# A change to a kernel

A Trainium2 kernel in Tile. Each change is traced through the code before it is run; then its result is given, and at the end why.

## The inputs

From the reference program:

~~~python
D_MODEL = 2048
BATCH = 1
SEQ = 256
DEPTH = 2
EPS = 1e-6
POOL_WINDOWS = (2, 4, 8, 16)
POOL_GROUPS = len(POOL_WINDOWS)
POOL_WIDTH = D_MODEL // 2
POOL_GC = POOL_WIDTH // POOL_GROUPS
DSA_HEADS = 16
DSA_HEAD_DIM = 64
DSA_WIDTH = DSA_HEADS * DSA_HEAD_DIM
IDX_HEADS = 16
IDX_DIM = 64
DSA_MAX_TOPK = 256
Q_BLOCK = 128
SWA_Q_HEADS = 32
SWA_KV_HEADS = 4
SWA_HEAD_DIM = 64
SWA_WIDTH = SWA_Q_HEADS * SWA_HEAD_DIM
WINDOW = 128
NUM_BUCKETS = 32
MAX_DISTANCE = 1024
BIAS_HEADS = 32
EVEN_SPLITS = (POOL_WIDTH, POOL_WIDTH,
               DSA_WIDTH, DSA_HEAD_DIM, DSA_HEAD_DIM,
               DSA_WIDTH,
               IDX_HEADS * IDX_DIM, IDX_DIM, IDX_HEADS)
EVEN_IN = sum(EVEN_SPLITS)
EVEN_OUT_IN = POOL_WIDTH + DSA_WIDTH
ODD_SPLITS = (SWA_WIDTH, SWA_KV_HEADS * SWA_HEAD_DIM, SWA_KV_HEADS * SWA_HEAD_DIM, SWA_WIDTH)
ODD_IN = sum(ODD_SPLITS)
DEPTH_2 = 1
N_HEADS = 8
HEAD_DIM = 128
ATTN_W = N_HEADS * HEAD_DIM
MOBA_BLOCK = 256
MOBA_TOPK = 3
LRU_CONV = 4
def setup_inputs(seed=0):
    out = dict(first_inputs(seed))
    for name, value in second_inputs(seed + 1).items():
        if name != "x":
            out[name + "_2"] = value
    return out
def setup_inputs(seed=0):
    import zlib
    import numpy as np
    out = dict(_drawn_inputs(seed))
    spreads = {}
    factors = {'even_norm': 2.721,
     'even_pool_scale': 5.976,
     'even_q_gain': 8.0,
     'even_k_gain': 8.0,
     'odd_norm': 8.0,
     'odd_q_gain': 8.0,
     'odd_k_gain': 8.0,
     'odd_sinks': 8.775,
     'norm_mix_g_2': 12.13,
     'gate_b_2': 30.915,
     'rel_table_2': 200.0,
     'lru_ba_2': 200.0,
     'lru_bx_2': 200.0,
     'norm_mlp_g_2': 110.139,
     'final_g_2': 21.78,
     'lru_conv_b_2': 64.0,
     'lru_lambda_2': 26.472,
     'w_attn_o_2': 7.786,
     'lru_conv_w_2': 8.0,
     'lru_wa_2': 8.0,
     'lru_wx_2': 8.0,
     'w_lru_o_2': 8.0}
    for name, (base, spread) in spreads.items():
        noise = np.random.default_rng([zlib.crc32(name.encode()), seed]).standard_normal(out[name].shape)
        drawn = base * np.exp(spread * noise) if base else spread * noise
        out[name] = jnp.asarray(drawn.astype(out[name].dtype))
    for name, factor in factors.items():
        out[name] = (out[name] * factor).astype(out[name].dtype)
    return out
~~~

## The kernel

This version passes the check below. Parts that the changes do not touch are left out, as marked.

~~~python
import math
from collections import deque
import concourse.bass as bass
import concourse.tile as tile
from concourse import mybir
F32 = mybir.dt.float32
F32R = mybir.dt.float32r
AF = mybir.ActivationFunctionType
ALU = mybir.AluOpType
AX = mybir.AxisListType
PSUM = bass.MemoryType.PSUM
DRAM = bass.MemoryType.DRAM
# ... lines 13 to 28 left out
UNITS = [
    ("w_pk", 2, 8 * 208), ("w_iq", 8, 2048), ("w_dq", 8, 2048), ("w_dg", 8, 2048),
    ("w_pi", 8, 2048), ("w_pw", 1, 2048), ("w_pg", 8, 2048), ("w_eo", 16, 2048),
    ("w_kv", 4, 2048), ("w_oq", 16, 2048), ("w_og", 16, 2048), ("w_oo", 16, 2048),
    ("w_mv", 8, 2048), ("w_mk", 8, 2048), ("w_mq", 8, 2048), ("w_xr", 8, 2048),
    ("w_gr", 8, 2048), ("w_lr", 1, 2048), ("w_sb", 8, 2048), ("w_sc", 8, 2048),
    ("w_sx", 8, 2048), ("w_g", 48, 2048), ("w_ao", 8, 2048), ("w_lo", 8, 2048),
    ("w_so", 8, 2048), ("w_mo", 16, 2048), ("w_up", 64, 2048), ("w_dn", 64, 2048),
]
# ... lines 38 to 44 stand in the diff
        self.plan = []
        self.bg = deque()
        self.later = []
        self.tickno = 0
        self.flags = set()
        self.D = {}
    def slot(self, shape=(128, 4, 256), dt=F32, name="s"):
        return self.p_slot.tile(list(shape), dt, tag="g4", name=name)
    def wk(self, shape, name="w"):
        return self.p_wk.tile(list(shape), F32, tag="wk", name=name)
    def sm(self, shape, name="m"):
        return self.p_sm.tile(list(shape), F32, tag="sm", name=name)
    def vec(self, name, c0=0, n=None):
        o, c = VCOLS[name]
        return self.V[:, o + c0:o + c0 + (n if n is not None else c)]
    def bank(self, shape, tag="g", name="pg"):
        return self.p_ps[tag].tile(list(shape), F32, tag=tag, name=name)
    def at(self, ticks, fn):
        self.later.append((self.tickno + ticks, fn))
    def tick(self):
# ... lines 65 to 69 left out
        if self.bg:
            try:
                next(self.bg[0])
            except StopIteration:
                self.bg.popleft()
                self.tick_bg()
    def tick_bg(self):
        if self.bg:
            try:
                next(self.bg[0])
            except StopIteration:
                self.bg.popleft()
# ... lines 82 to 87 stand in the diff
            assert n < 400, flag
    def wait(self, flag):
        while flag not in self.flags:
            yield
    def build_stream(self):
        self.units = []
        for op in self.plan:
            for u in op["units"]:
                self.units.append(u)
# ... lines 97 to 103 stand in the diff
            cols = dict((n, c) for n, _, c in UNITS)[name]
            t = self.p_raw.tile([128, 2048], F32, tag="raw", name="raw")
# ... lines 106 to 129 stand in the diff
            if op.get("pre"):
                op["pre"]()
            nh = 2 * len(op["units"])
# ... lines 133 to 142 stand in the diff
        nu = len(units)
        def half(j, hi, lo):
# ... lines 145 to 151 stand in the diff
            for m in range(4):
                o = st["b"][m // 2][:, m % 2, :]
                ms = slice(m * 128, m * 128 + 128)
                for kl in range(2):
                    kc = 2 * hh + kl
                    first = j == 0 and kl == 0 and m % 2 == 0
                    end = last and kl == 1
                    nc.tensor.matmul(o, hv[:, kl, ms], xh[:, kc, :], start=first, stop=False,
                                     skip_group_check=True)
                    nc.tensor.matmul(o, hv[:, kl, ms], xl[:, kc, :], start=False, stop=False,
                                     skip_group_check=True)
                    nc.tensor.matmul(o, lv[:, kl, ms], xh[:, kc, :], start=False, stop=end,
                                     skip_group_check=True)
        self.plan.append(dict(units=units, half=half, evac=lambda: evac(st["b"]), pre=pre))
    def op_a(self, units, kper, width, xs, evac):
        nc = self.nc
        st = {}
        nh = 2 * len(units)
        def half(j, hi, lo):
            if j == 0:
                st["b"] = [self.bank([128, 512]) for _ in range(2)]
            hv = hi.rearrange("p (k n) -> p k n", k=kper)
            lv = lo.rearrange("p (k n) -> p k n", k=kper)
            for b in range(2):
                o = st["b"][b][:, :width]
# ... lines 177 to 183 stand in the diff
                    nc.tensor.matmul(o, xh[:, c % 4, bs], lv[:, kl, :], start=False, stop=False)
                    nc.tensor.matmul(o, xl[:, c % 4, bs], hv[:, kl, :], start=False, stop=end)
        self.plan.append(dict(units=units, half=half, evac=lambda: evac(st["b"])))
    def split(self, src, hi, lo):
        self.nc.scalar.activation(out=hi, in_=src, func=AF.Copy)
        self.nc.vector.tensor_tensor(out=lo, in0=src, in1=hi, op=ALU.subtract)
    def prep(self, key, j, xt, gname):
# ... lines 191 to 197 left out
        else:
            hi = self.slot(dt=F32R, name="xh")
            lo = self.slot(dt=F32R, name="xl")
# ... lines 201 to 219 left out
    def rchain(self, key):
        nc = self.nc
        N = self.D[key]
        a1, R = N["a1"], N["R"]
        ps = self.bank([128, 258], "o")
        nc.tensor.matmul(ps[:, 0:256], self.ones, a1, start=True, stop=True, skip_group_check=True)
        for b in range(2):
            nc.tensor.matmul(ps[:, 256 + b:257 + b], a1[:, 128 * b:128 * b + 128],
                             self.ones[:, 0:1], start=False, stop=True, skip_group_check=True)
        v = self.p_sm.tile([128, 258], F32, tag="Rv", name="Rv", bufs=1)
        nc.vector.tensor_scalar(out=v, in0=ps, scalar1=1.0 / DM, scalar2=EPS,
                                op0=ALU.mult, op1=ALU.add)
        nc.vector.reciprocal(out=v, in_=v)
        nc.scalar.activation(out=R, in_=v, func=AF.Sqrt)
    def rb2(self, key):
        return self.D[key]["rb"].unsqueeze(1).to_broadcast([128, 2, 256])
    def ev_r(self, key, banks, dst):
        for i in range(2):
            self.nc.vector.tensor_tensor(out=dst[:, 2 * i:2 * i + 2, :], in0=banks[i],
                                         in1=self.rb2(key), op=ALU.mult)
    def silu2(self, key, banks, dst):
        nc = self.nc
        t = self.slot(name="st")
        self.ev_r(key, banks, t)
        th = self.slot(name="th")
        nc.scalar.activation(out=th, in_=t, func=AF.Tanh, scale=0.5)
        nc.vector.scalar_tensor_tensor(out=dst, in0=th, scalar=1.0, in1=t, op0=ALU.add, op1=ALU.mult)
    def resid(self, banks, xt):
        for i in range(2):
            self.nc.vector.tensor_tensor(out=xt[:, 2 * i:2 * i + 2, :], in0=banks[i],
                                         in1=xt[:, 2 * i:2 * i + 2, :], op=ALU.add)
    def op_resid(self, wname, xs, key, gname, units_of=None):
        for j in range(4):
            def ev(banks, j=j):
                self.resid(banks, self.x[j])
                self.prep(key, j, self.x[j], gname)
                if j == 3:
# ... lines 257 to 276 stand in the diff
            d2 = self.p_dram.tile([128, n * 384], F32, name=f"bt{i}b", tag=f"bt{i}b")
# ... lines 278 to 287 stand in the diff
    def attn(self, nh, tab, smm, scal, pv, pvout, sink=None, sel=None, gate=None, per=8, done=None):
        nc = self.nc
        tiles = []
        step = per // 4
        for g in range(nh // per):
            for a in range(per // 4):
                h0 = g * per + a
                tiles += [(g, 0, h0, 4), (g, 1, h0, 2), (g, 1, h0 + 2 * step, 2)]
        n = len(tiles)
        st = {}
        PT = {}
        bias = {}
        counts = {}
        pvq = deque()
        def load(i):
# ... lines 303 to 346 stand in the diff
                i0 += k if b else 0
                if sel is not None:
                    bm = self.wk([128, k, nk], "bm")
                    nc.gpsimd.tensor_tensor(out=bm, in0=bsl,
# ... lines 351 to 381 stand in the diff
            yield
        while pvq:
            _, g3, b3 = pvq.popleft()
            yield from self.pv_go(g3, b3, PT, per, pv, pvout)
            yield
        if done:
            self.flags.add(done)
# ... lines 389 to 403 left out
    def gated_out(self, key, sgates, flag):
        nc = self.nc
        def pvout(o, g, b):
            yield from self.wait(flag(g))
# ... lines 408 to 413 left out
    def put_split(self, key, g, b, t):
        Y = self.D.setdefault(key, {})
# ... lines 416 to 418 left out
        hi, lo = Y[g]
        self.split(t, hi[:, :, bs], lo[:, :, bs])
    def norm_k(self, src, nh, dst_off=0):
# ... lines 422 to 428 left out
        nc.vector.reciprocal(out=ss[:, :nh], in_=ss[:, :nh])
# ... lines 430 to 452 left out
    def plan_even(self):
        nc, D = self.nc, self.D
        xs = self.xs("n0")
# ... lines 456 to 488 left out
        for j in range(2):
            def ev(banks, j=j):
                t = self.slot(name="iq")
                self.ev_r("n0", banks, t)
                D["iq"].append(t)
                if j == 1:
                    self.bg.append(self.idx())
# ... lines 496 to 498 left out
        for j in range(2):
            def ev(banks, j=j):
                t = self.slot(name="dq")
                self.ev_r("n0", banks, t)
                D["dq"].append(t)
                self.at(1, self.norm_q(t, D["ers"], 4 * j))
                if j == 1:
# ... lines 506 to 523 stand in the diff
            hv = hi.rearrange("p (k n) -> p k n", k=4)
            lv = lo.rearrange("p (k n) -> p k n", k=4)
            st["b"] = [self.bank([128, 2, 256]) for _ in range(2)]
            for gl in range(2):
                g = 2 * hh + gl
                xh, xl = D["pp"][g // 2]
                for m in range(2):
                    o = st["b"][gl][:, m, :]
                    ms = slice(m * 128, m * 128 + 128)
# ... lines 533 to 546 left out
        self.plan.append(dict(units=[("w_pw", 0)], half=half))
        D["ey"] = {}
        for j in range(2):
            def ev(banks, j=j):
                t = self.slot(name="psg")
                self.silu2("n0", banks, t)
                y = self.slot(name="pyy")
                nc.vector.scalar_tensor_tensor(out=y, in0=t, scalar=0.5, in1=D["py"][j],
                                               op0=ALU.mult, op1=ALU.mult)
                hi, lo = self.slot(dt=F32R, name="yh"), self.slot(dt=F32R, name="yl")
# ... lines 557 to 564 stand in the diff
        nc, D = self.nc, self.D
        a = self.slot(name="pa")
        self.ev_r("n0", banks, a)
        w4 = self.slot(name="pw")
        for gl in range(2):
            g = 2 * j + gl
            w = (2, 4, 8, 16)[g]
            src = a[:, 2 * gl:2 * gl + 2, :]
# ... lines 573 to 590 left out
        hi, lo = self.slot(dt=F32R, name="pph"), self.slot(dt=F32R, name="ppl")
        self.split(w4, hi, lo)
        D["pp"].append((hi, lo))
    def idx(self):
        nc, D = self.nc, self.D
        im = self.cst[:, C_IM:C_IM + 256]
        at = self.slot((128, 384), name="acc")
        acc = [at[:, 0:128], at[:, 128:384]]
# ... lines 599 to 605 stand in the diff
                h = h0 + 2 * i
# ... lines 607 to 614 stand in the diff
                    h = h0 + 2 * i
                    a = 64 * (h % 2)
                    nc.tensor.matmul(ps[:, i, :],
# ... lines 618 to 628 stand in the diff
                m8 = self.sm([128, 8], "m8")
                nc.vector.max(out=m8, in_=acc[b])
                nc.vector.match_replace(out=acc[b], in_to_replace=m8, in_values=acc[b],
# ... lines 632 to 637 left out
        nc, D = self.nc, self.D
# ... lines 639 to 647 left out
    def plan_odd(self):
        nc, D = self.nc, self.D
        xs = self.xs("n1")
# ... lines 651 to 675 left out
        for j in range(4):
# ... lines 677 to 687 left out
            def evg(banks, j=j):
                t = self.slot(name="osg")
                self.silu2("n1", banks, t)
                D["osg"].append(t)
                self.flags.add(f"osg{j}")
            self.op_b([("w_oq", 4 * j + k) for k in range(4)], xs, evq)
            self.op_b([("w_og", 4 * j + k) for k in range(4)], xs, evg)
# ... lines 695 to 701 stand in the diff
            a = 64 * (h % 2)
            nc.tensor.matmul(o, D["oq"][h // 8][a:a + 64, (h // 2) % 4, 128 * b:128 * b + 128],
                             D["okT"][a:a + 64, h // 8, 0:nk], start=True, stop=True)
        return self.attn(
            32, 1, smm, lambda h, b: D["ors"][:, b, h:h + 1],
            lambda h, c: D["ov"][c][:, 256 + 64 * (h // 8):320 + 64 * (h // 8)],
            self.gated_out("oy", lambda: D["osg"], lambda g: f"osg{g}"),
            sink=True, gate=lambda g: f"oq{g}", done="odone")
    def plan_mix(self):
        nc, D = self.nc, self.D
        xs = self.xs("n2")
        D["mv"], D["mk"], D["mq"] = [], [], []
        for j in range(2):
            def ev(banks, j=j):
                t = self.slot((128, 2, 512), name="mv")
                for b in range(2):
                    nc.vector.tensor_scalar(out=t[:, b, :], in0=banks[b],
                                            scalar1=D["n2"]["R"][:, 256 + b:257 + b], scalar2=None,
                                            op0=ALU.mult)
                D["mv"].append(t)
            self.op_a([("w_mv", 4 * j + k) for k in range(4)], 2, 512, xs, ev)
        for j in range(2):
            def ev(banks, j=j):
                t = self.slot(name="mk")
                self.ev_r("n2", banks, t)
                D["mk"].append(t)
            self.op_b([("w_mk", 4 * j + k) for k in range(4)], xs, ev)
        for j in range(2):
            def ev(banks, j=j):
                t = self.slot(name="mq")
                for i in range(2):
                    nc.vector.scalar_tensor_tensor(
                        out=t[:, 2 * i:2 * i + 2, :], in0=banks[i], scalar=128 ** -0.5,
                        in1=self.rb2("n2"), op0=ALU.mult, op1=ALU.mult)
                D["mq"].append(t)
                self.flags.add(f"mq{j}")
                if j == 0:
                    self.bg.append(self.attn_mix())
            self.op_b([("w_mq", 4 * j + k) for k in range(4)], xs, ev)
        D["xc"], D["xcs"], D["gl"] = [], [], []
        for j in range(2):
            def evx(banks, j=j):
                t = self.slot(name="xr")
                self.ev_r("n2", banks, t)
                self.bg.append(self.lru_conv(t, j))
            def evg(banks, j=j):
                t = self.slot(name="gr")
                self.ev_r("n2", banks, t)
                self.bg.append(self.gelu2(t, j))
            self.op_b([("w_xr", 4 * j + k) for k in range(4)], xs, evx)
            self.op_b([("w_gr", 4 * j + k) for k in range(4)], xs, evg)
        D["scc"], D["ycs"] = {}, {}
        for j in range(2):
            def evc(banks, j=j):
                t = self.slot(name="scc")
                self.ev_r("n2", banks, t)
                D["scc"][j] = t
            def evx(banks, j=j):
                t = self.slot(name="scx")
                self.ev_r("n2", banks, t)
                c = D["scc"][j]
                nc.vector.tensor_tensor(out=c, in0=c, in1=t, op=ALU.mult)
            def evb(banks, j=j):
                t = self.slot(name="scb")
                self.ev_r("n2", banks, t)
                self.bg.append(self.short_conv(D["scc"][j], t, j))
            self.op_b([("w_sc", 4 * j + k) for k in range(4)], xs, evc)
            self.op_b([("w_sx", 4 * j + k) for k in range(4)], xs, evx)
            self.op_b([("w_sb", 4 * j + k) for k in range(4)], xs, evb)
        D["ri"] = []
        def half(hh, hi, lo):
            hv = hi.rearrange("p (k n) -> p k n", k=8)
            lv = lo.rearrange("p (k n) -> p k n", k=8)
            xh, xl = D["xcs"][hh]
            r4, i4 = self.slot(name="r4"), self.slot(name="i4")
            for c in range(4):
                ps = self.bank([128, 2, 256])
                for s in range(2):
# ... lines 780 to 782 left out
                    nc.tensor.matmul(ps[:, s, :], hv[:, k, :], xl[:, c, :], start=False, stop=False,
                                     skip_group_check=True)
                    nc.tensor.matmul(ps[:, s, :], lv[:, k, :], xh[:, c, :], start=False, stop=True,
                                     skip_group_check=True)
                for s, (d, bn) in enumerate([(r4, "ba"), (i4, "bx")]):
                    nc.scalar.activation(out=d[:, c, :], in_=ps[:, s, :], func=AF.Sigmoid,
                                         bias=self.vec(bn, 4 * hh + c, 1))
            self.bg.append(self.lru(hh, r4, i4))
        self.plan.append(dict(units=[("w_lr", 0)], half=half, pre=lambda: self.until("xc1")))
        D["mix"], D["ms"] = {}, {}
        for br, wy, key, flag in [(2, "w_so", "ycs", "yc1"), (1, "w_lo", "hs", "hs1"),
                                  (0, "w_ao", "ma", "mdone")]:
            for j in range(4):
                st = {}
                def evg(banks, br=br, j=j, st=st):
                    t = self.slot(name="gp")
                    self.ev_r("n2", banks, t)
                    for c in range(4):
                        nc.scalar.activation(out=t[:, c, :], in_=t[:, c, :], func=AF.Sigmoid,
                                             bias=self.vec("gate_b", 16 * br + 4 * j + c, 1))
                    st["g"] = t
                def evy(banks, br=br, j=j, st=st):
# ... lines 805 to 807 left out
                    for i in range(2):
                        sl = slice(2 * i, 2 * i + 2)
                        d = m[:, sl, :] if br == 2 else self.wk([128, 2, 256], "mt")
                        nc.vector.tensor_tensor(out=d, in0=banks[i], in1=st["g"][:, sl, :], op=ALU.mult)
                        if br != 2:
                            nc.vector.tensor_tensor(out=m[:, sl, :], in0=m[:, sl, :], in1=d, op=ALU.add)
                    if br == 0:
                        hi, lo = self.slot(dt=F32R, name="mh"), self.slot(dt=F32R, name="ml")
                        self.split(m, hi, lo)
# ... lines 817 to 825 stand in the diff
            nc.tensor.matmul(o, D["mq"][h // 4][:, h % 4, 128 * b:128 * b + 128],
                             D["mk"][h // 4][:, h % 4, 0:nk], start=True, stop=True)
        def pvout(o, g, b):
# ... lines 829 to 835 left out
    def conv(self, dst, src, w, taps, j, bias=None):
# ... lines 837 to 854 left out
        D = self.D
        t = self.slot(name="xc")
        yield from self.conv(t, src, "conv_w", 4, j, "conv_b")
        hi, lo = self.slot(dt=F32R, name="xch"), self.slot(dt=F32R, name="xcl")
# ... lines 859 to 863 left out
    def short_conv(self, cx, b, j):
        nc, D = self.nc, self.D
        t = self.slot(name="yc")
        yield from self.conv(t, cx, "sc_w", 3, j)
        nc.vector.tensor_tensor(out=t, in0=t, in1=b, op=ALU.mult)
        hi, lo = self.slot(dt=F32R, name="ych"), self.slot(dt=F32R, name="ycl")
        self.split(t, hi, lo)
        D["ycs"][j] = (hi, lo)
        self.flags.add(f"yc{j}")
        yield
# ... lines 874 to 885 left out
    def softplus8(self):
# ... lines 887 to 893 left out
        nc.vector.reciprocal(out=z, in_=z)
# ... lines 895 to 897 left out
        for n in (15, 13, 11, 9, 7, 5, 3, 1):
            nc.vector.tensor_tensor(out=s, in0=s, in1=z2, op=ALU.mult)
            nc.vector.tensor_scalar(out=s, in0=s, scalar1=1.0 / n, scalar2=None, op0=ALU.add)
        nc.vector.tensor_tensor(out=s, in0=s, in1=z, op=ALU.mult)
        nc.vector.tensor_scalar(out=z, in0=lam, scalar1=-1.0, scalar2=0.0, op0=ALU.mult, op1=ALU.max)
        nc.vector.scalar_tensor_tensor(out=z, in0=s, scalar=2.0, in1=z, op0=ALU.mult, op1=ALU.add)
        self.nsp8 = self.p_sm.tile([128, 8], F32, tag="nsp8", name="nsp8", bufs=1)
        nc.vector.tensor_scalar(out=self.nsp8, in0=z, scalar1=-8.0, scalar2=None, op0=ALU.mult)
    def lru(self, j, r4, i4):
        nc, D = self.nc, self.D
        a4 = self.slot(name="a4")
        m4 = self.slot(name="m4")
        for c in range(4):
            nc.scalar.activation(out=m4[:, c, :], in_=r4[:, c, :], func=AF.Tanh,
                                 scale=self.nsp8[:, 4 * j + c:4 * j + c + 1])
        for c in range(4):
            nc.scalar.activation(out=a4[:, c, :], in_=r4[:, c, :], func=AF.Exp,
                                 scale=self.nsp8[:, 4 * j + c:4 * j + c + 1])
        yield
        for c in range(4):
            t = self.wk([128, 256], "lt")
            nc.vector.tensor_scalar(out=t, in0=m4[:, c, :], scalar1=-1.0, scalar2=1.0,
                                    op0=ALU.mult, op1=ALU.add)
            nc.vector.reciprocal(out=t, in_=t)
            nc.vector.scalar_tensor_tensor(out=m4[:, c, :], in0=m4[:, c, :], scalar=-2.0, in1=t,
                                           op0=ALU.mult, op1=ALU.mult)
            yield
        nc.scalar.activation(out=m4, in_=m4, func=AF.Sqrt)
        yield
        nc.vector.tensor_tensor(out=m4, in0=m4, in1=i4, op=ALU.mult)
        nc.vector.tensor_tensor(out=m4, in0=m4, in1=D["xc"][j], op=ALU.mult)
        yield
        for c in range(4):
            nc.vector.tensor_tensor_scan(out=r4[:, c, :], data0=a4[:, c, :], data1=m4[:, c, :],
                                         initial=0.0, op0=ALU.mult, op1=ALU.add)
        yield
        nc.vector.scalar_tensor_tensor(out=r4, in0=r4, scalar=0.5, in1=D["gl"][j], op0=ALU.mult,
                                       op1=ALU.mult)
        hi, lo = self.slot(dt=F32R, name="hsh"), self.slot(dt=F32R, name="hsl")
        self.split(r4, hi, lo)
        D.setdefault("hs", {})[j] = (hi, lo)
        self.flags.add(f"hs{j}")
        yield
    def plan_mlp(self):
        nc, D = self.nc, self.D
        for f in range(2):
            D[f"ff{f}"] = []
            for j in range(8):
                def ev(banks, f=f):
                    u = self.slot(name="up")
                    for i in range(2):
                        nc.vector.scalar_tensor_tensor(
                            out=u[:, 2 * i:2 * i + 2, :], in0=banks[i], scalar=0.0,
                            in1=self.rb2("n3"), op0=ALU.max, op1=ALU.mult)
                    nc.vector.tensor_tensor(out=u, in0=u, in1=u, op=ALU.mult)
                    hi, lo = self.slot(dt=F32R, name="fh"), self.slot(dt=F32R, name="fl")
                    self.split(u, hi, lo)
                    D[f"ff{f}"].append((hi, lo))
                self.op_b([("w_up", 32 * f + 4 * j + k) for k in range(4)], self.xs("n3"), ev)
            for j in range(4):
                def ev(banks, f=f, j=j):
                    self.resid(banks, self.x[j])
# ... lines 960 to 966 stand in the diff
        rb = D["final"]["rb"].unsqueeze(1).to_broadcast([128, 4, 256])
        for j in range(4):
            t = D["final"]["xs"][j]
            nc.vector.tensor_tensor(out=t, in0=t, in1=rb, op=ALU.mult)
            nc.sync.dma_start(out=self.out[j], in_=t.rearrange("p c t -> p (c t)"))
    def go(self):
        nc, tc = self.nc, self.tc
        from contextlib import ExitStack
        with ExitStack() as es:
            ec = es.enter_context
# ... lines 977 to 995 stand in the diff
            self.ones = p_c.tile([128, 128], F32, name="ones")
            self.nsink = p_c.tile([128, 32], F32, name="nsink")
            nc.gpsimd.dma_start(out=self.V, in_=self.A["vecs"])
            nc.gpsimd.dma_start(out=self.cst, in_=self.A["consts"])
            nc.vector.memset(self.ones, 1.0)
            s = self.A["sinks"]
            nc.gpsimd.dma_start(out=self.nsink, in_=bass.AP(tensor=s.tensor, offset=s.offset,
                                                           ap=[[0, 128], [1, 32]]))
            self.plan_even()
            if self.stop != "even":
                self.plan_odd()
                if self.stop != "odd":
                    self.plan_mix()
# ... lines 1009 to 1023 stand in the diff
                    nc.sync.dma_start(out=self.out[j], in_=self.x[j].rearrange("p c t -> p (c t)"))
            else:
# ... lines 1026 to 1087 left out
    oh = np.zeros((33, 3, 384), np.float32)
# ... lines 1089 to 1103 left out
    A = {n: nc.dram_tensor(f"in_{n}", a.shape, mybir.dt.from_np(a.dtype), kind="ExternalInput").ap()
         for n, a in arrays.items()}
# ... lines 1106 to 1112 left out
~~~

## The check

Each version is built for the chip and then run in the instruction-level simulator with its race detector on. The run must end, and the outputs must be finite and agree with the reference within bounds. A version can fail by a data race, a semaphore race, a deadlock, NaN or inf, wrong values, a read of memory that it has not written, or a refusal by the build. The simulator fills memory that was never written with NaN and refuses most reads of bytes that still belong to an earlier tile. Tile gives a tile its slot at its first write; tiles of one tag take their slots in the order in which the code first writes them, while other ready work may be reordered; a deadlock over slots is found when the kernel is built. The race detector takes semaphore waits and drains, with what follows from them, as order. Queue order serves between TensorE's matmuls and transposes, except in the row-tile case below; on another engine it does not order a compute instruction's write after an earlier compute instruction's read, whatever the distance. It also counts as data races, when nothing orders them, two engines on one PSUM bank and 32-partition quadrant, reads included; two matmuls from different row tiles of one tiling mode into one bank and quadrant; and two Pool instructions in which different Q7 cores both read or both write the same 16 partitions, the cores being counted from each operand's start partition. A wait on an engine's compute instruction covers its earlier compute instructions. Most reads of SBUF or PSUM bytes last written under another tensor's name are refused, padding included.

## Change 1, to the kernel above

~~~diff
--- before.py
+++ after.py
@@ -38,7 +38,7 @@
 class Kern:
     RAW = 4
     AHEAD = 2
-    NSLOT = 32
+    NSLOT = 29
     def __init__(self, nc, tc, A, out, stop=None, dbg=None):
         self.nc, self.tc, self.A, self.out = nc, tc, A, out
         self.stop, self.dbg = stop, dbg or {}
@@ -82,6 +82,8 @@
                 self.tick_bg()
     def until(self, flag):
         n = 0
+        if flag not in self.flags:
+            self.flush()
         while flag not in self.flags:
             self.tick()
             n += 1
@@ -97,7 +99,8 @@
         self.raw = {}
         self.hl = {}
         self.n_dma = 0
-        self.n_split = 0
+        self.n_split = self.n_hi = 0
+        self.pending = None
     def dma_to(self, u):
         while self.n_dma <= min(u, len(self.units) - 1):
             name, i = self.units[self.n_dma]
@@ -106,24 +109,35 @@
             self.nc.sync.dma_start(out=t[:, :cols], in_=self.A[name][i])
             self.raw[self.n_dma] = (t, cols)
             self.n_dma += 1
-    def split_to(self, h):
-        nc = self.nc
-        while self.n_split <= min(h, 2 * len(self.units) - 1):
-            s = self.n_split
-            u = s // 2
-            self.dma_to(u)
-            raw, cols = self.raw[u]
+    def hi_to(self, h):
+        while self.n_hi <= min(h, 2 * len(self.units) - 1):
+            s = self.n_hi
+            self.dma_to(s // 2)
+            raw, cols = self.raw[s // 2]
             w = cols // 2
             src = raw[:, (s % 2) * w:(s % 2) * w + w]
-            hi = self.p_hi.tile([128, 1024], F32R, tag="hi", name="hi")
-            lo = self.p_lo.tile([128, 1024], F32R, tag="lo", name="lo")
-            nc.scalar.activation(out=hi[:, :w], in_=src, func=AF.Copy)
-            nc.vector.tensor_tensor(out=lo[:, :w], in0=src, in1=hi[:, :w], op=ALU.subtract)
-            self.hl[s] = (hi[:, :w], lo[:, :w])
+            hi = self.p_hi.tile([128, 1024], F32R, tag="hi", name="hi")[:, :w]
+            self.nc.scalar.activation(out=hi, in_=src, func=AF.Copy)
+            self.hl[s] = (src, hi)
+            self.n_hi += 1
+    def split_to(self, h):
+        h = min(h, 2 * len(self.units) - 1)
+        while self.n_split <= h:
+            s = self.n_split
+            self.hi_to(s)
+            src, hi = self.hl[s]
+            lo = self.p_lo.tile([128, 1024], F32R, tag="lo", name="lo")[:, :hi.shape[1]]
+            self.nc.vector.tensor_tensor(out=lo, in0=src, in1=hi, op=ALU.subtract)
+            self.hl[s] = (hi, lo)
             self.n_split += 1
             if s % 2:
-                del self.raw[u]
-                self.dma_to(u + self.RAW)
+                del self.raw[s // 2]
+                self.dma_to(s // 2 + self.RAW)
+        self.hi_to(h + 1)
+    def flush(self):
+        if self.pending:
+            ev, self.pending = self.pending, None
+            ev()
     def run(self):
         i = 0
         for op in self.plan:
@@ -133,10 +147,12 @@
             for j in range(nh):
                 self.split_to(i + self.AHEAD)
                 op["half"](j, *self.hl.pop(i))
-                if j == nh - 1 and op.get("evac"):
-                    op["evac"]()
+                self.flush()
                 self.tick()
                 i += 1
+            if nh:
+                self.pending = op.get("evac")
+        self.flush()
     def op_b(self, units, xs, evac, pre=None):
         nc = self.nc
         st = {}
@@ -145,7 +161,7 @@
             kq, hh = j // 2, j % 2
             if j == 0:
                 st["b"] = [self.bank([128, 2, 256]) for _ in range(2)]
-            xh, xl = xs()[kq]
+            xh, xl = xs(kq)
             hv = hi.rearrange("p (k n) -> p k n", k=2)
             lv = lo.rearrange("p (k n) -> p k n", k=2)
             last = j == 2 * nu - 1
@@ -177,7 +193,7 @@
                 bs = slice(b * 128, b * 128 + 128)
                 for kl in range(kper):
                     c = j * kper + kl
-                    xh, xl = xs()[c // 4]
+                    xh, xl = xs(c // 4)
                     first = c == 0
                     end = j == nh - 1 and kl == kper - 1
                     nc.tensor.matmul(o, xh[:, c % 4, bs], hv[:, kl, :], start=first, stop=False)
@@ -257,20 +273,15 @@
                     self.at(3, lambda: self.rchain(key))
             self.op_b([(wname, 4 * j + k) for k in range(4)], xs, ev)
     def xs(self, key):
-        return lambda: self.D[key]["xs"]
+        return lambda k: self.D[key]["xs"][k]
     def bias_tables(self):
         nc = self.nc
-        rel = self.p_sm.tile([33, 40], F32, tag="rel", name="rel", bufs=1)
-        nc.vector.memset(rel[32:33, :], 1.0)
-        nc.gpsimd.dma_start(out=rel[0:32, 0:32], in_=self.A["rel_bias"])
-        nc.gpsimd.dma_start(out=rel[0:32, 32:40], in_=self.A["rel_table"])
         self.btab = []
+        rel, ohs = self.boh
         for i, (c0, n) in enumerate([(0, 16), (0, 32), (32, 8)]):
-            oh = self.wk([33, 384], "oh")
-            nc.gpsimd.dma_start(out=oh, in_=self.A["onehot"][:, 384 * i:384 * i + 384])
             ps = self.bank([128, 384], "t")
-            nc.tensor.matmul(ps[0:n, :], rel[:, c0:c0 + n], oh, start=True, stop=True)
-            sb = self.wk([32, 384], "bt")
+            nc.tensor.matmul(ps[0:n, :], rel[:, c0:c0 + n], ohs[i], start=True, stop=True)
+            sb = self.slot((32, 384), name="bt")
             nc.vector.tensor_copy(out=sb[0:n, :], in_=ps[0:n, :])
             d1 = self.p_dram.tile([n, 384], F32, name=f"bt{i}a", tag=f"bt{i}a")
             nc.gpsimd.dma_start(out=d1, in_=sb[0:n, :])
@@ -278,10 +289,22 @@
             nc.gpsimd.dma_start(out=d2, in_=bass.AP(tensor=d1.tensor, offset=d1.offset,
                                                     ap=[[0, 128], [1, n * 384]]))
             self.btab.append((d2, n))
+    def bias_inputs(self):
+        nc = self.nc
+        rel = self.p_sm.tile([33, 40], F32, tag="rel", name="rel", bufs=1)
+        nc.vector.memset(rel[32:33, :], 1.0)
+        nc.gpsimd.dma_start(out=rel[0:32, 0:32], in_=self.A["rel_bias"])
+        nc.gpsimd.dma_start(out=rel[0:32, 32:40], in_=self.A["rel_table"])
+        ohs = []
+        for i in range(3):
+            oh = self.slot((33, 384), name="oh")
+            nc.gpsimd.dma_start(out=oh, in_=self.A["onehot"][:, 384 * i:384 * i + 384])
+            ohs.append(oh)
+        self.boh = (rel, ohs)
     def bias_load(self, i, h0, step):
         d2, n = self.btab[i]
         t = self.slot(name="bias")
-        self.nc.gpsimd.dma_start(out=t, in_=bass.AP(
+        self.nc.sync.dma_start(out=t, in_=bass.AP(
             tensor=d2.tensor, offset=d2.offset + h0 * 384 + 127,
             ap=[[n * 384 - 1, 128], [384 * step, 4], [1, 256]]))
         return t
@@ -303,44 +326,17 @@
             if i < n and tiles[i][1] == 0:
                 bias[tiles[i][2]] = self.bias_load(tab, tiles[i][2], step)
         load(0)
-        for t in range(n + 2):
+        S, L, E = {}, {}, {}
+        for t in range(n + 6):
             if t < n:
                 g, b, h0, k = tiles[t]
                 if gate:
                     yield from self.wait(gate(g))
                 nk = 128 * (b + 1)
-                load(t + 2)
+                load(t + 3)
                 ps = self.bank([128, k, nk], "s")
                 for i in range(k):
                     smm(ps[:, i, :], h0 + step * i, b, nk)
-            if t >= 2:
-                g2, b2, h2, k2 = tiles[t - 2]
-                e2, _ = st.pop(t - 2)
-                pt = self.bank([128, 4, 128], "t")
-                for i in range(k2):
-                    for c in range(b2 + 1):
-                        nc.tensor.transpose(pt[:, i * (b2 + 1) + c, :],
-                                            e2[:, i, c * 128:c * 128 + 128], self.ident)
-                if (g2, b2) not in PT:
-                    PT[(g2, b2)] = [self.slot((128, 8, 128), name="PT") for _ in range(b2 + 1)]
-                o = h2 % per
-                o = 4 * (o % step) + o // step
-                for c in range(b2 + 1):
-                    nc.scalar.activation(
-                        out=PT[(g2, b2)][c][:, o:o + k2, :],
-                        in_=pt.rearrange("p (i c) q -> p i c q", c=b2 + 1)[:, :, c, :], func=AF.Copy)
-                counts[(g2, b2)] = counts.get((g2, b2), 0) + k2
-                if counts[(g2, b2)] == per:
-                    pvq.append((t + 1, g2, b2))
-            if t >= 1 and t - 1 < n:
-                g1, b1, h1, k1 = tiles[t - 1]
-                e, sm = st[t - 1]
-                rs = self.sm([128, 4, 1], "rs")
-                nc.vector.reciprocal(out=rs[:, :k1, :], in_=sm[:, :k1].unsqueeze(2))
-                nc.vector.tensor_tensor(out=e, in0=e,
-                                        in1=rs[:, :k1, :].to_broadcast([128, k1, 128 * (b1 + 1)]),
-                                        op=ALU.mult)
-            if t < n:
                 if b == 0:
                     bt, i0 = bias[h0], 0
                 bsl = bt[:, i0:i0 + k, 256 - nk:256]
@@ -351,31 +347,73 @@
                                             in1=sel[b].unsqueeze(1).to_broadcast([128, k, nk]),
                                             op=ALU.add)
                     bsl = bm
-                L = self.wk([128, k, nk], "L")
+                S[t] = (ps, bsl)
+            if t - 5 in E and E[t - 5][0] == "t":
+                g, b, h0, k = tiles[t - 5]
+                pt = E.pop(t - 5)[1]
+                if (g, b) not in PT:
+                    PT[(g, b)] = [self.slot((128, 8, 128), name="PT") for _ in range(b + 1)]
+                o = h0 % per
+                o = 4 * (o % step) + o // step
+                for c in range(b + 1):
+                    nc.scalar.activation(
+                        out=PT[(g, b)][c][:, o:o + k, :],
+                        in_=pt.rearrange("p (i c) q -> p i c q", c=b + 1)[:, :, c, :], func=AF.Copy)
+                counts[(g, b)] = counts.get((g, b), 0) + k
+                if counts[(g, b)] == per:
+                    pvq.append((t + 1, g, b))
+            if t - 4 in E:
+                g, b, h0, k = tiles[t - 4]
+                e = E[t - 4][1]
+                pt = self.bank([128, 4, 128], "t")
+                for i in range(k):
+                    for c in range(b + 1):
+                        nc.tensor.transpose(pt[:, i * (b + 1) + c, :],
+                                            e[:, i, c * 128:c * 128 + 128], self.ident)
+                E[t - 4] = ("t", pt)
+            if t - 3 in E:
+                g, b, h0, k = tiles[t - 3]
+                _, e, sm = E[t - 3]
+                rs = self.sm([128, 4, 1], "rs")
+                nc.vector.reciprocal(out=rs[:, :k, :], in_=sm[:, :k].unsqueeze(2))
+                nc.vector.tensor_tensor(out=e, in0=e,
+                                        in1=rs[:, :k, :].to_broadcast([128, k, 128 * (b + 1)]),
+                                        op=ALU.mult)
+            if t - 2 in L:
+                g, b, h0, k = tiles[t - 2]
+                l, mx = L.pop(t - 2)
+                hs = slice(h0, h0 + step * (k - 1) + 1, step)
+                sm = self.sm([128, 4], "sum")
+                e = self.wk([128, k, 128 * (b + 1)], "e")
+                for i in range(k):
+                    nc.scalar.activation(out=e[:, i, :], in_=l[:, i, :], func=AF.Exp,
+                                         bias=mx[:, i:i + 1], accum_out=sm[:, i:i + 1])
+                if sink is not None:
+                    d = self.sm([128, 4], "sd")
+                    nc.gpsimd.tensor_tensor(out=d[:, :k], in0=mx[:, :k], in1=self.nsink[:, hs],
+                                            op=ALU.subtract)
+                    nc.scalar.activation(out=d[:, :k], in_=d[:, :k], func=AF.Exp)
+                    nc.gpsimd.tensor_tensor(out=sm[:, :k], in0=sm[:, :k], in1=d[:, :k], op=ALU.add)
+                E[t - 2] = ("e", e, sm)
+            if t - 1 in S:
+                g, b, h0, k = tiles[t - 1]
+                nk = 128 * (b + 1)
+                ps, bsl = S.pop(t - 1)
+                l = self.wk([128, k, nk], "L")
                 if scal is None:
-                    nc.vector.tensor_tensor(out=L, in0=ps, in1=bsl, op=ALU.add)
+                    nc.vector.tensor_tensor(out=l, in0=ps, in1=bsl, op=ALU.add)
                 else:
                     for i in range(k):
                         nc.vector.scalar_tensor_tensor(
-                            out=L[:, i, :], in0=ps[:, i, :], scalar=scal(h0 + step * i, b),
+                            out=l[:, i, :], in0=ps[:, i, :], scalar=scal(h0 + step * i, b),
                             in1=bsl[:, i, :], op0=ALU.mult, op1=ALU.add)
                 mx = self.sm([128, 4], "mx")
-                nc.vector.tensor_reduce(out=mx[:, :k], in_=L, axis=AX.X, op=ALU.max, negate=True)
+                nc.vector.tensor_reduce(out=mx[:, :k], in_=l, axis=AX.X, op=ALU.max, negate=True)
                 if sink is not None:
-                    nc.vector.tensor_tensor(out=mx[:, :k], in0=mx[:, :k],
-                                            in1=self.nsink[:, h0:h0 + step * (k - 1) + 1:step], op=ALU.min)
-                sm = self.sm([128, 4], "sum")
-                e = self.wk([128, k, nk], "e")
-                for i in range(k):
-                    nc.scalar.activation(out=e[:, i, :], in_=L[:, i, :], func=AF.Exp,
-                                         bias=mx[:, i:i + 1], accum_out=sm[:, i:i + 1])
-                if sink is not None:
-                    d = self.sm([128, 4], "sd")
-                    nc.vector.tensor_tensor(out=d[:, :k], in0=mx[:, :k],
-                                            in1=self.nsink[:, h0:h0 + step * (k - 1) + 1:step], op=ALU.subtract)
-                    nc.scalar.activation(out=d[:, :k], in_=d[:, :k], func=AF.Exp)
-                    nc.vector.tensor_tensor(out=sm[:, :k], in0=sm[:, :k], in1=d[:, :k], op=ALU.add)
-                st[t] = (e, sm)
+                    hs = slice(h0, h0 + step * (k - 1) + 1, step)
+                    nc.vector.tensor_tensor(out=mx[:, :k], in0=mx[:, :k], in1=self.nsink[:, hs],
+                                            op=ALU.min)
+                L[t - 1] = (l, mx)
             while pvq and pvq[0][0] <= t:
                 _, g3, b3 = pvq.popleft()
                 yield from self.pv_go(g3, b3, PT, per, pv, pvout)
@@ -506,18 +544,20 @@
                     self.bg.append(self.attn_even())
             self.op_b([("w_dq", 4 * j + k) for k in range(4)], xs, ev)
         D["esg"] = []
-        for j in range(2):
-            def ev(banks, j=j):
-                t = self.slot(name="esg")
-                self.silu2("n0", banks, t)
-                D["esg"].append(t)
-                self.flags.add(f"esg{j}")
-            self.op_b([("w_dg", 4 * j + k) for k in range(4)], xs, ev)
+        def ev_dg(banks, j):
+            t = self.slot(name="esg")
+            self.silu2("n0", banks, t)
+            D["esg"].append(t)
+            self.flags.add(f"esg{j}")
+        def group_dg(j):
+            self.op_b([("w_dg", 4 * j + k) for k in range(4)], xs, lambda banks: ev_dg(banks, j))
+        group_dg(0)
         D["pp"] = []
         for j in range(2):
             def ev(banks, j=j):
                 self.pool_window(banks, j)
             self.op_b([("w_pi", 4 * j + k) for k in range(4)], xs, ev)
+        group_dg(1)
         D["py"] = []
         st = {}
         def half(hh, hi, lo):
@@ -557,8 +597,8 @@
                 self.split(y, hi, lo)
                 D["ey"][j] = (hi, lo)
             self.op_b([("w_pg", 4 * j + k) for k in range(4)], xs, ev)
-        def ys():
-            return [D["ey"][0], D["ey"][1], D["edy"][0], D["edy"][1]]
+        def ys(k):
+            return D["ey"][k] if k < 2 else D["edy"][k - 2]
         self.plan.append(dict(units=[], half=None, pre=lambda: self.until("edone")))
         self.op_resid("w_eo", ys, "n1", "odd_norm")
     def pool_window(self, banks, j):
@@ -599,7 +639,7 @@
         D["sel"] = acc
         tiles = [(0, h, 4) for h in (0, 1, 8, 9)] + \
             [(1, h, 2) for h in (0, 1, 4, 5, 8, 9, 12, 13)]
-        prev = None
+        P, Q = {}, {}
         def accumulate(b, h0, k, r):
             nk = 128 * (b + 1)
             for i in range(k):
@@ -607,8 +647,9 @@
                 nc.vector.scalar_tensor_tensor(
                     out=acc[b], in0=r[:, i, :], scalar=D["pk"][b][:, 192 + h:193 + h],
                     in1=im[:, 256 - nk:256] if h == 0 else acc[b], op0=ALU.mult, op1=ALU.add)
-        for b, h0, k in tiles + [(None, 0, 0)]:
-            if b is not None:
+        for t in range(len(tiles) + 2):
+            if t < len(tiles):
+                b, h0, k = tiles[t]
                 nk = 128 * (b + 1)
                 ps = self.bank([128, k, nk], "s")
                 for i in range(k):
@@ -618,11 +659,14 @@
                                      D["iq"][h // 8][a:a + 64, (h // 2) % 4, 128 * b:128 * b + 128],
                                      D["ikT"][a:a + 64, 0:nk], start=i == 0, stop=True,
                                      skip_group_check=True)
-                r = self.wk([128, k, nk], "rl")
-                nc.scalar.activation(out=r, in_=ps, func=AF.Relu)
-            if prev:
-                accumulate(*prev)
-            prev = (b, h0, k, r) if b is not None else None
+                P[t] = ps
+            if t - 2 in Q:
+                accumulate(*tiles[t - 2], Q.pop(t - 2))
+            if t - 1 in P:
+                b, h0, k = tiles[t - 1]
+                r = self.wk([128, k, 128 * (b + 1)], "rl")
+                nc.scalar.activation(out=r, in_=P.pop(t - 1), func=AF.Relu)
+                Q[t - 1] = r
             yield
         for rnd in range(8):
             for b in range(2):
@@ -695,7 +739,7 @@
         def pre():
             self.until("odone")
         self.plan.append(dict(units=[], half=None, pre=pre))
-        self.op_resid("w_oo", lambda: [D["oy"][g] for g in range(4)], "n2", "mix_norm")
+        self.op_resid("w_oo", lambda k: D["oy"][k], "n2", "mix_norm")
     def attn_odd(self):
         nc, D = self.nc, self.D
         def smm(o, h, b, nk):
@@ -817,9 +861,9 @@
                         D["ms"][j] = (hi, lo)
                 self.op_b([("w_g", 16 * br + 4 * j + k) for k in range(4)], xs, evg)
                 self.op_b([(wy, 2 * j + k) for k in range(2)],
-                          lambda key=key: [D[key][g] for g in range(2)], evy,
+                          lambda k, key=key: D[key][k], evy,
                           pre=lambda flag=flag: self.until(flag))
-        self.op_resid("w_mo", lambda: [D["ms"][g] for g in range(4)], "n3", "mlp_norm")
+        self.op_resid("w_mo", lambda k: D["ms"][k], "n3", "mlp_norm")
     def attn_mix(self):
         nc, D = self.nc, self.D
         def smm(o, h, b, nk):
@@ -960,7 +1004,7 @@
                     if f == 1:
                         self.prep("final", j, self.x[j], "final_g")
                 self.op_b([("w_dn", 16 * j + 8 * f + k) for k in range(8)],
-                          lambda f=f: D[f"ff{f}"], ev)
+                          lambda k, f=f: D[f"ff{f}"][k], ev)
     def final(self):
         nc, D = self.nc, self.D
         self.rchain("final")
@@ -977,19 +1021,14 @@
             p_c = ec(tc.tile_pool(name="c", bufs=1))
             self.p_sm = ec(tc.tile_pool(name="sm", bufs=8))
             self.p_raw = ec(tc.tile_pool(name="raw", bufs=self.RAW))
-            self.p_hi = ec(tc.tile_pool(name="hi", bufs=self.AHEAD + 1))
+            self.p_hi = ec(tc.tile_pool(name="hi", bufs=self.AHEAD + 2))
             self.p_lo = ec(tc.tile_pool(name="lo", bufs=self.AHEAD + 1))
-            self.p_wk = ec(tc.tile_pool(name="wk", bufs=6))
+            self.p_wk = ec(tc.tile_pool(name="wk", bufs=9))
             self.p_slot = ec(tc.tile_pool(name="slot", bufs=self.NSLOT))
             self.p_dram = ec(tc.tile_pool(name="dr", bufs=1, space=DRAM))
             self.p_ps = {k: ec(tc.tile_pool(name="ps" + k, bufs=n, space=PSUM))
                          for k, n in [("g", 4), ("s", 2), ("t", 1), ("o", 1)]}
             ec(tc.manual_schedule())
-            self.x = []
-            for j in range(4):
-                t = self.slot(name=f"x{j}")
-                nc.sync.dma_start(out=t, in_=self.A["xT"][j].rearrange("p (c t) -> p c t", c=4))
-                self.x.append(t)
             self.V = p_c.tile([128, NV], F32, name="V")
             self.cst = p_c.tile([128, NC], F32, name="cst")
             self.ident = self.cst[:, C_ID:C_ID + 128]
@@ -1009,15 +1048,23 @@
                     if self.stop != "mix":
                         self.plan_mlp()
             self.build_stream()
+            self.x = []
+            for j in range(4):
+                t = self.slot(name=f"x{j}")
+                nc.sync.dma_start(out=t, in_=self.A["xT"][j].rearrange("p (c t) -> p c t", c=4))
+                self.x.append(t)
+                if j < 2:
+                    self.dma_to(j)
             self.dma_to(self.RAW - 1)
+            self.bias_inputs()
             for j in range(4):
+                self.split_to(j // 2)
                 self.prep("n0", j, self.x[j], "even_norm")
-            self.rchain("n0")
-            self.split_to(0)
+            self.at(2, lambda: self.rchain("n0"))
             nc.vector.tensor_scalar(out=self.nsink, in0=self.nsink, scalar1=-1.0, scalar2=None,
                                     op0=ALU.mult)
-            self.at(3, self.bias_tables)
-            self.at(5, self.softplus8)
+            self.at(6, self.bias_tables)
+            self.at(8, self.softplus8)
             self.run()
             if self.stop:
                 for j in range(4):
~~~

### Trace

1. The hunks, in order.
 - `NSLOT` 32 to 29, tag `g4`.
 - `until` flushes first if the flag is absent.
 - `split_to` is divided into `hi_to` and `split_to` (tags `hi`, `lo`, `raw`).
 - `run` defers `evac` past the next op's first half (PSUM tag `g`, 4 banks).
 - `xs(k)` replaces `xs()[k]`.
 - `bias_tables` is split, with `oh` and `bt` in `g4`; `bias_load` moves to SP.
 - `attn` becomes a deeper pipeline (PSUM `s`, `t`; tags `wk`, `sm`), with sink arithmetic on Pool.
 - `w_dg` group 1 moves behind `w_pi`.
 - `idx` becomes a three-stage pipeline.
 - The lambdas take `k`.
 - `hi` bufs go 3 to 4 and `wk` bufs 6 to 9; the start-up order changes.

2. Space. `hi` grows by 4 KiB and `wk` by 3 x 2 KiB (k*nk = 512 floats), 10 KiB in all; `g4` shrinks by 3 x 4 KiB. The net is minus 2 KiB, so space closes.

3. Splitting. First trip: `split_to(0)` makes hi 0, lo 0, then `hi_to(1)`. In `run` with i=0, `split_to(2)` gives lo 0..2 and hi 0..3: four hi and three lo live, matching bufs 4 and 3. `del self.raw[s // 2]` comes after both halves' hi and lo, while `hi_to(h + 1)` opens at most the next raw unit, which `dma_to` loaded earlier. At the end both are clamped by `2 * len(self.units) - 1`. At i=1, `split_to(3)` first writes hi 4 only after half 0 was emitted, so hi 0 is free. No circle here.

4. Does the deferred `evac` starve PSUM `g`? The pending op holds 2 banks and the next op takes 2 at j=0, 4 of 4; `flush` then releases two. For `w_lr`, half 0 opens one bank per c, each read by its own Sigmoids before the next c. The pending `w_sb` banks hold 2, and c=2 takes the bank c=0 released. `g4` already mixes the lasting `x` tiles with short ones, so slots are taken from the free ones, as a ring could not do. This closes.

5. Does a first half read data that its predecessor's evac has not made? `w_kv` and `w_up` half 0 read `xs(0)`, made by the j=0 evac. `w_dn` half 0 reads `ff{f}[0]`; entry 7 is flushed after that half and read at j=14. `w_pw` half 1 reads `D["pp"][1]`, flushed in `group_dg(1)` half 0. `w_mo` reads `ms[0]` first. `w_eo` reads `ey[0]` first, and `ey[1]` at j=2. The indexing per k carries these.

6. `attn` trips. t=0 scores into `s`; t=1 makes `l`, `mx`; t=2 makes `e`, `sm`; t=3 normalises; t=4 transposes; t=5 copies out, before the t=5 transpose takes the single `t` bank. The last tile n-1 is copied at t=n+4, inside `range(n + 6)`. `s` has 2 banks: tile t is written before tile t-1 is read, and tile t-2 was read in trip t-1. `wk` holds about `bm` x2, `l` x2, `e` x3, below 9. The Pool operands `mx`, `nsink`, `d`, `sm` are SBUF, legal under the Trainium skill's PSUM page. Tile inserts the waits.

7. `idx`: `P[t]` at t, Relu at t+1, accumulate at t+2; the last is t = 13 of `range(14)`, accumulating tile 11. Closed. `bias_inputs` fills `rel` and `ohs` before tick 6 uses them. `bt` goes through `sb[0:n]` only, written by the copy.

8. Is 29 enough for `g4`? The mix stage holds much. When `w_lr` half 0 begins, the tiles with later readers are:
 - `x`: 4, residuals to the end.
 - `n2` xs: 4 pairs, 8, read by every `w_g` op.
 - `ma`: 2 pairs, 4, read by `w_ao` last. `attn_mix` is ahead of both `lru_conv` generators in FIFO `bg`, and `until("xc1")` guarantees it is done.
 - `xc`: 2, read in `lru`.
 - `xcs`: 2 pairs, 4.
 - `gl`: 2, read in `lru`, if `gelu2` 1 has run.
 - `ycs[0]`: 1 pair, 2, if `short_conv` 0 has run.
 - `scc[1]`: 1.
 The sum is 27. Half 0 adds `r4`, `i4`: 29, exactly full. Its matmuls end `xcs[0]`: 27.

9. Next, `flush` runs the pending `evb` of `w_sb` 1, whose first line after the half is `t = self.slot(name="scb")`: 28. It appends `short_conv` 1 behind `lru(0)`, since the half already appended `lru`. In the old order the evac ran first and `short_conv` 1 stood ahead, able to give back `scc[1]`, `scb` and `yc`.

10. The tick then starts `lru(0)`: the Tanh loop writes `m4` (29) and the Exp loop writes `a4` (30). `r4`, `i4`, `xc[0]` and `gl[0]` are all read in later yields. No tile of step 8 has its last reader before this Exp. The nearest release is `xcs[1]`, whose readers are half 1's matmuls. Half 1 evacuates through Sigmoids into new `r4`, `i4` slots, which are first written after `a4` in code order, on ScalarE behind the blocked Exp. The Trainium skill's PSUM page gives the ScalarE queue as strict FIFO. Slot 30 does not exist.

11. Could `bg` lag so that `lru(0)` does not start there? If `short_conv` 0 is still queued, `ycs[0]` (2) is absent but `scc[0]`, `scb[0]` (2) are held instead, leaving 28 after the flush. If half 1 comes with it unfinished, its `r4`, `i4` make 30 before `xcs[1]` ends. Finishing it only restores step 9's count. A lagging `gelu2` still holds its input `gr`, so `gl` stays counted.

12. Check against the old constant: after half 1, 28 - 1 + the extra pair and conv tiles give about 31, within 32. That agrees with the passing code and shows that 29 lies beneath its own peak. The lines inside `lru_conv`, `gelu2` and `put_split` are left out, so counts of `gl` and `ma` rest on `D["gl"][j]` and `hi, lo = Y[g]`.

13. Weighing: the deferred evacuations, hi lookahead and attention pipeline close. The slot budget does not: the mix stage needs a 30th `g4` slot whose release stands behind the waiting write. The forecast is a slot deadlock found at build. What could spare it is a left-out line that holds fewer tiles.

Verdict before the run: it deadlocks (chance of passing: 17 in 100).

### Result

The version deadlocked.

~~~text
DeadlockException: Deadlock detected!
Tile pg_12327 (needed by I-12329, InstMatmult from kernel.py::175) is waiting for a slot of tag 'g' of pool 'psg' (bufs=4); all of that tag's slots are held by pg_12283, pg_12292, pg_12301, pg_12310.
Tile raw_12359 (needed by I-12360, InstDMACopy from kernel.py::109) is waiting for a slot of tag 'raw' (without tag= or offset=, a tile's tag is its name) of pool 'raw' (bufs=4); all of that tag's slots are held by raw_12076, raw_12134, raw_12192, raw_12277.
Tile i4_12282 (needed by I-12291, InstActivation from kernel.py::832) is waiting for a slot of tag 'g4' of pool 'slot' (bufs=29); all of that tag's slots are held by a4_12265, gr_10301, gr_10802, i4_12225, m4_12266, r4_12224, r4_12281, scb_12262, scc_11775, x0_102, x1_106, x2_110, x3_112, xc_10076, xc_10547, xh_7643, xh_7887, xh_8132, xh_8365, xl_7644, xl_7888, xl_8133, xl_8366, ych_11653, ycl_11654, yh_9827, yh_9966, yl_9828, yl_9967.
If the tiles on a line above must be live at the same time, raise bufs= for their tag or give some of them another tag.
  line 1154, in kernel: with tile.TileContext(nc) as tc:
~~~

## Trying a fix

Steps 8 to 10 find it: `NSLOT = 29`. The third line's 29 holders are 28 tiles plus `r4_12281`, and `i4_12282` is the thirtieth; `xcs[1]` is already released. The repair here supplies 30 slots; one buffer fewer in `wk` helps pay.

~~~diff
--- before.py
+++ after.py
@@ -39,5 +39,5 @@
     RAW = 4
     AHEAD = 2
-    NSLOT = 29
+    NSLOT = 30
     def __init__(self, nc, tc, A, out, stop=None, dbg=None):
         self.nc, self.tc, self.A, self.out = nc, tc, A, out
@@ -1024,5 +1024,5 @@
             self.p_hi = ec(tc.tile_pool(name="hi", bufs=self.AHEAD + 2))
             self.p_lo = ec(tc.tile_pool(name="lo", bufs=self.AHEAD + 1))
-            self.p_wk = ec(tc.tile_pool(name="wk", bufs=9))
+            self.p_wk = ec(tc.tile_pool(name="wk", bufs=8))
             self.p_slot = ec(tc.tile_pool(name="slot", bufs=self.NSLOT))
             self.p_dram = ec(tc.tile_pool(name="dr", bufs=1, space=DRAM))
~~~

`i4_12282` gets slot 30. The next peak is `m` of the first `w_so` evacuation: 29 tiles with `lru(1)` and `gp` live, then 30, exactly full. The last `w_up` evacuation of f=0 needs 29. Space: 4 KiB more and 2 KiB less equal the passing kernel's total. `attn` holds about five `wk` tiles, so 8 should do. The risks are a left-out line that takes a slot at the second peak, or a race that the deadlock hid. Chance of passing: 77 in 100.

The patched version passed the check.

The run confirms that 30 `g4` slots and 8 `wk` buffers suffice, though not on a chip; the thirtieth slot cures the shortage. The patch gives up one of the three slots that the change saved and one of its three added `wk` buffers. That the second peak is exactly full rests on left-out lines of `tick` and `conv`, and the passing run does not count it. The smaller `wk` was not tested alone.

## Why change 1 failed

Rule, from the check: a first write waits for a free slot of its tag, and the build fails where no release can come before it.

Before the change, 32 slots protected these lines. The order differed too: the last `w_sb` evacuation ran before the first `w_lr` half, so `short_conv` for j=1 stood ahead of the first `lru` in `bg`. No run tests whether that order would fit in 29 slots.

On a chip. The build stops while the instructions are being ordered, so no program exists and nothing reaches a chip.

The trace in hindsight. The forecast was right. Steps 8 and 9 decided it: 27 live, plus scb 28, with `short_conv` 1 behind `lru(0)`.

Step 10 is false in "behind the blocked Exp": the message lists `a4` among the holders, so the Exp was not the blocked write. Its "No tile of step 8 has its last reader before this Exp" holds for code order, but does not keep `xcs[1]` from being released before the Exp runs. Half 1's matmuls need only four `g` banks and end `xcs[1]` independently of it. With `m4` and `a4` the count is 28 + 2 - 2 = 28; `r4` makes 29, and `i4` needs the thirtieth. Step 11 repeats the slip in "make 30 before `xcs[1]` ends": those matmuls can finish first.

Step 12's "about 31" has no printed derivation and no run counted it. It therefore cannot show "that 29 lies beneath its own peak"; the message shows the shortage for the new order, and the patched version shows that 30 is enough there. Its doubt over `gl` and `ma` is settled: two gr and four yh/yl are held.

Step 6 counts too many `wk` tiles: in code order `l` of tile t-2 is read before `l` of t-1 is written, and `e` of t-4 before `e` of t-2 is written. At most five are live at once, not seven; its conclusion, below 9, holds.

To carry over. When a change lowers a tag's `bufs` and also defers evacuations, list the tiles live where generators are queued, count their later first writes, and subtract only tiles whose last readers (matmuls on another engine included) can run before the blocked write.
